# A change to a kernel

A Trainium2 kernel in raw Bass. Each change is traced through the code before it is run; then its result is given, and at the end why.

## The inputs

From the reference program:

~~~python
D_MODEL = 1024
BATCH = 1
SEQ = 256
DEPTH = 2
N_MIXERS = 2
N_GLA_LAYERS = (DEPTH + 1) // 2
N_SB_LAYERS = DEPTH // 2
D_FF = 2816
EPS = 1e-6
GLA_HEADS = 4
GLA_DK = D_MODEL // 2
GLA_DV = D_MODEL
GLA_HK = GLA_DK // GLA_HEADS
GLA_HV = GLA_DV // GLA_HEADS
GLA_GATE_RANK = 16
GLA_GATE_TAU = 16.0
GLA_CHUNK = 64
GLA_IN_COLS = GLA_DK + GLA_DK + GLA_DV + GLA_DV + GLA_GATE_RANK
SB_HEADS = 16
SB_HD = D_MODEL // SB_HEADS
SB_QBLOCK = 128
SB_IN_COLS = 3 * D_MODEL
DEPTH_2 = 1
D_MIX = D_MODEL
D_CONV = D_MIX // 2
D_ATTN = D_MIX - D_CONV
CONV_WIDTH = 3
CONV_GROUPS = 8
HEAD_DIM = 64
V_DIM = 2 * HEAD_DIM
N_HEADS = D_ATTN // V_DIM
Q_WIDTH = N_HEADS * 2 * HEAD_DIM
D_IN = 3 * D_CONV + 2 * Q_WIDTH + N_HEADS * V_DIM
Q_BLOCK = 128
N_EXPERT_GROUPS = 4
EXPERTS_PER_GROUP = 8
TOP_K = 2
D_EXPERT = D_MODEL // 2
_drawn_inputs = setup_inputs
def setup_inputs(seed=0):
    out = dict(first_inputs(seed))
    for name, value in second_inputs(seed + 1).items():
        if name != "x":
            out[name + "_2"] = value
    return out
def setup_inputs(seed=0):
    import zlib
    import numpy as np
    out = dict(_drawn_inputs(seed))
    spreads = {}
    factors = {'conv_out_g_2': 12.511,
     'q_norm_g_2': 4.094,
     'k_norm_g_2': 4.936,
     'lambda_k2_2': 3.907,
     'attn_subln_g_2': 13.408,
     'lambda_q1_2': 2.948,
     'ffn_norm_g_2': 5.352}
    for name, (base, spread) in spreads.items():
        noise = np.random.default_rng([zlib.crc32(name.encode()), seed]).standard_normal(out[name].shape)
        drawn = base * np.exp(spread * noise) if base else spread * noise
        out[name] = __import__('jax').numpy.asarray(drawn.astype(out[name].dtype))
    for name, factor in factors.items():
        out[name] = (out[name] * factor).astype(out[name].dtype)
    return out
~~~

## The kernel

This version passes the check below. Parts that the changes do not touch are left out, as marked.

~~~python
from contextlib import ExitStack
import numpy as np
import concourse.bass as bass
from concourse import mybir
F32 = mybir.dt.float32
F32R = mybir.dt.float32r
I32 = mybir.dt.int32
U32 = mybir.dt.uint32
ALU = mybir.AluOpType
ACT = mybir.ActivationFunctionType
AX = mybir.AxisListType.X
P = 128
TOKENS = 256
TT = TOKENS // P
D = 1024
KD = D // P
EPS = 1e-6
BANK = 512
# ... lines 19 to 32 left out
SB_HEADS, SB_HD = 16, 64
# ... lines 34 to 43 left out
GROUPS, PER_GROUP, EXPERTS = 4, 8, 32
# ... lines 45 to 50 left out
ITEMS = MAX_BATCHES * TILES
# ... lines 52 to 62 left out
def build(nc, t, out):
    ctx = ExitStack()
    with ctx:
        def sb(name, shape, dt=F32):
            return ctx.enter_context(nc.sbuf_tensor(name, shape, dt))
# ... lines 68 to 71 left out
        low = sb("low", [P, RING, SLOT], F32R)
        high = sb("high", [P, RING, SLOT], F32R)
        raw = sb("raw", [P, RING, SLOT])
        scratch = sb("scratch", [P, SCRATCH])
        pair_ring = nc.alloc_sbuf_tensor_at("pair_ring", [P, PAIRS, PAIR], F32, offset=ring_at)
        tables_at = -(-nc.sbuf_base // 32) * 32
# ... lines 78 to 83 stand in the diff
        inner_sb = sb("inner_sb", [P, 2, 2 * CHUNK])
        gate, act_tok = (inner_sb[:, i, :].rearrange("p (a n) -> p a n", a=TT) for i in range(2))
        proj = sb("proj", [P, TT, GLA_COLS])
        extra_pairs = nc.alloc_sbuf_tensor_at("extra_pairs", [P, 2, PAIR], F32, offset=extra_at)
        x = sb("x", [P, TT, D])
        h = sb("h", [P, TT, D])
        gain = sb("gain", [P, 2, D])
        gainT = sb("gainT", [P, 8 * KD])
        mean_sq = sb("mean_sq", [P, TT])
        mean_sq6 = sb("mean_sq6", [P, TT])
        rms = sb("rms", [P, TT])
        rstd = sb("rstd", [P, TT])
# ... lines 96 to 98 left out
        ident = sb("ident", [P, P])
        ones = sb("ones", [P, TOKENS])
        suffix = sb("suffix", [P, P])
        strict = sb("strict", [P, P])
        causal = sb("causal", [P, P])
        levels = sb("levels", [P, len(LEVELS), P])
        wgk2 = sb("wgk2", [GLA_RANK, GLA_HEADS * GLA_K])
        bgk = sb("bgk", [P, GLA_HEADS])
        gla_gain = sb("gla_gain", [P, GLA_V])
        gkw = sb("gkw", [P, KD, GLA_RANK])
# ... lines 109 to 116 stand in the diff
            def take(self, n):
                self.at += n
                assert self.at <= SCRATCH, self.at
                return scratch[:, self.at - n:self.at]
        psum = ctx.enter_context(nc.psum_tensor("psum", [P, 8, BANK], F32))
        def banks(a, n=1):
            return psum[:, a:a + n, :].rearrange("p b n -> p (b n)")
# ... lines 124 to 127 left out
        BLOCK = [banks(4, 2), banks(6, 2)]
# ... lines 129 to 136 left out
        pool_step, dve_step, act_step = sem("pool_step"), sem("dve_step"), sem("act_step")
        x_loaded = [sem("x_loaded0"), sem("x_loaded1")]
        first_rows_loaded, rows_loaded, rows_turned, gainT_set, gain_loaded = sem("first_rows_loaded"), sem("rows_loaded"), sem("rows_turned"), sem("gainT_set"), sem("gain_loaded")
        small_loaded, mix_loaded = sem("small_loaded"), sem("mix_loaded")
        small_high, small_low = sem("small_high"), sem("small_low")
        x_half, gained, squares, rstd_ready, h_ready = (sem(n) for n in ("x_half", "gained", "squares", "rstd_ready",
# ... lines 143 to 146 left out
        turned, turn_high, turn_low = sem("turned"), sem("turn_high"), sem("turn_low")
# ... lines 148 to 160 left out
        e = {n: sem("moe_" + n) for n in ("logits", "gexp_in", "gexp", "picked", "ranks", "slots", "plan", "tables",
# ... lines 162 to 172 left out
        GAIN_AT = {0: 0, 3: KD, 1: 2 * KD, 4: 3 * KD, 2: 4 * KD, 5: 5 * KD, 7: 6 * KD, 8: 7 * KD}
        TURN_OF_NORM = {0: 0, 1: 1, 2: 3, 3: 4, 4: 5, 5: 7, 7: 8, 8: 10}
# ... lines 175 to 188 left out
        def round_piece(act, p, r=0):
# ... lines 190 to 192 left out
            act.activation(high[:, p % RING, :], raw_of(p), ACT.Copy).then_inc(rounded, 1)
        def split_piece(dve, p, r=0):
            dve.wait_ge(rounded, p + 1 + scales_with(r, 3))
            dve.tensor_tensor(low[:, p % RING, :], raw_of(p), high[:, p % RING, :].bitcast(F32),
                              ALU.subtract).then_inc(split, 1)
# ... lines 198 to 250 left out
        def add_y(dve, k, tt, scale, last_piece):
            for j in range(2):
# ... lines 253 to 257 left out
                dve.scalar_tensor_tensor(x[:, tt, c], Y[tt][:, c], scale, x[:, tt, c], ALU.mult, ALU.add).then_inc(x_half, 1)
                if k == 6:
                    dve.wait_ge(x_half, half_no(6, tt, j) + 1)
                    dve.tensor_tensor(h[:, tt, c], x[:, tt, c], gain[:, 0, c], ALU.mult).then_inc(gained, 1)
        def wait_x(eng, k, tt, j):
            if k == 0:
                eng.wait_ge(x_loaded[tt], 16)
            elif k == 7:
                eng.wait_ge(gained, 2 * tt + j + 1)
            else:
                eng.wait_ge(x_half, half_no(k, tt, j) + 1)
        def mean_act(act, k, tt):
# ... lines 270 to 272 left out
            of, to = {6: (x, mean_sq6), 7: (h, mean_sq)}.get(k, (x, mean_sq))
            act.activation(square[:, :], of[:, tt, :], ACT.Square, scale=float(D) ** -0.5,
                           accum_out=to[:, tt:tt + 1]).then_inc(squares, 1)
        rstd6, of_gained = stat[:, 2:4], stat[:, 4:6]
        def root_act(act, k):
# ... lines 278 to 281 left out
            act.activation(rms[:, :], {6: mean_sq6[:, :], 7: of_gained}.get(k, mean_sq[:, :]), ACT.Sqrt, bias=eps[:, :]).then_inc(roots, 1)
        def rstd_dve(dve, k):
            dve.wait_ge(roots, k + 1)
            dve.reciprocal(rstd[:, :], rms[:, :]).then_inc(rstd_ready, 1)
        def rstd_dve_67(dve, step):
# ... lines 287 to 293 left out
            dve.wait_ge(roots, 8)
            step(dve.reciprocal(rstd[:, :], rms[:, :]))
            dve.tensor_tensor(rstd[:, :], rstd[:, :], rstd6, ALU.mult).then_inc(rstd_ready, 2)
        def have_rstd(eng, k):
            eng.wait_ge(rstd_ready, k + 1)
# ... lines 299 to 312 stand in the diff
            for j in range(2):
                wait_x(pe, k, tt, j)
                for i in range(4):
                    kk = 4 * j + i
                    ins = pe.transpose(banks(X_BANK[tt][j])[:, i * P:(i + 1) * P],
                                       (h if k == 7 else x)[:, tt, kk * P:(kk + 1) * P], ident[:, :])
                ins.then_inc(turned, 1)
        def x_turn_act(act, k, tt, halves=(0, 1)):
            act.wait_ge(gainT_set, 1 if k == 0 else 2)
            for j in halves:
                act.wait_ge(turned, 4 * TURN_OF_NORM[k] + 2 * tt + j + 1)
                for i in range(4):
                    kk = 4 * j + i
                    g_at = GAIN_AT[k] + kk
                    ins = act.activation(hT_high[:, kk, tt * P:(tt + 1) * P], banks(X_BANK[tt][j])[:, i * P:(i + 1) * P],
                                         ACT.Copy, scale=gainT[:, g_at:g_at + 1])
                ins.then_inc(turn_high, 1)
        def x_turn_dve(dve, k, tt, halves=(0, 1)):
            for j in halves:
                dve.wait_ge(turn_high, 4 * TURN_OF_NORM[k] + 2 * tt + j + 1)
                for i in range(4):
                    kk, tok = 4 * j + i, slice(tt * P, (tt + 1) * P)
                    g_at = GAIN_AT[k] + kk
                    ins = dve.scalar_tensor_tensor(hT_low[:, kk, tok], banks(X_BANK[tt][j])[:, i * P:(i + 1) * P],
# ... lines 337 to 343 stand in the diff
            products(0, 0)
            x_turn_pe(pe, k, 1)
            turned_half(pe, k, 0, 1)
            products(1, 0)
            for j in range(2):
# ... lines 349 to 372 left out
        def tail_dve(dve, step, k, first, second, scale, between):
            if k == 7:
                dve.wait_ge(gain_loaded, 32)
# ... lines 376 to 394 left out
        def gate_up_pe(pe, q, half, tt):
            for k in range(4):
                if isinstance(q, int) and q == 0 and tt == 0 and k == 2:
                    pe.wait_ge(split, 1)
                kk, tok = 4 * half + k, slice(tt * P, (tt + 1) * P)
# ... lines 400 to 405 left out
        def gate_up_turned_pe(pe, q, half, c):
# ... lines 407 to 409 left out
            for k in range(4):
                kk = 4 * half + k
                both_parts = hT[:, :, kk * TOKENS:(kk + 1) * TOKENS]
                for i in range(2):
                    w_high, _, to = block(k, i)
                    pe.matmul(to.rearrange("p (o n) -> p o n", o=2), w_high, both_parts, start=kk == 0, stop=False,
                              skip_group_check=True)
            for k in range(4):
                kk = 4 * half + k
                for i in range(2):
                    _, w_low, to = block(k, i)
                    ins = pe.matmul(to[:, 0:TOKENS], w_low, hT_high[:, kk, :], start=False, stop=kk == KD - 1,
                                    skip_group_check=True)
# ... lines 423 to 430 left out
        def down_product(pe, p, tt, k, n, start):
            tok, cols = slice(tt * P, (tt + 1) * P), slice(n * BANK, (n + 1) * BANK)
            return product(pe, Y[tt][:, cols], aT_high[:, k, tok], aT_low[:, k, tok], two_k(high, p)[:, k, cols],
                           two_k(low, p)[:, k, cols], start=start)
        def down_tile(pe, p, tt, start=False):
# ... lines 436 to 448 left out
        def ffn_pe(pe, i, k, k_next):
# ... lines 450 to 485 left out
            if i == 0:
                pe.wait_ge(rows_loaded, 16 * len(gain_rows))
                n = 3 * FIRST_ROWS
                pe.transpose(GAIN_ROWS[:, 0:n], later_gains, ident[0:n, 0:n]).then_inc(rows_turned, 1)
# ... lines 490 to 515 left out
        def gate_act(act, tt, counter, value):
            act.wait_ge(counter, value)
            act.activation(gate[:, tt, :], GU[tt][:, 0:CHUNK], ACT.Silu, scale=rstd[:, tt:tt + 1]).then_inc(gate_ready, 1)
# ... lines 519 to 528 left out
        def ffn_act(act, i, k, k_next, aside=lambda: None):
# ... lines 530 to 533 left out
            def inner_of(tt, number):
                act.wait_ge(a_turned, number)
                act.activation(inner_tile(aT_high, tt), turned_inner(tt), ACT.Copy).then_inc(a_high, 1)
# ... lines 537 to 539 left out
            def block_high_act(n, number):
                act.wait_ge(block_act, number + n)
                act.activation(aT_high[:, n, :], inner_sb[:, n, 0:TOKENS], ACT.Copy).then_inc(block_high, 1)
# ... lines 543 to 577 left out
        def ffn_dve(dve, step, i, k, k_next, early=lambda: None, aside=lambda: None):
            b, done, a_done = FIRST_PIECE[f"ffn{i}"], N_CHUNKS * i, AS * i
            def inner(number):
                dve.wait_ge(a_high, number)
                dve.tensor_tensor(flat(aT_low), FIRST_TURN, flat(aT_high).bitcast(F32), ALU.subtract).then_inc(a_low, 1)
            def inner_of(tt, number):
                dve.wait_ge(a_high, number)
                dve.tensor_tensor(inner_tile(aT_low, tt), turned_inner(tt), inner_tile(aT_high, tt).bitcast(F32),
                                  ALU.subtract).then_inc(a_low, 1)
            def block_sum(n, counter, value, lows):
# ... lines 588 to 590 left out
                parts = BLOCK[n].rearrange("p (w i n) -> p w i n", w=2, i=2)
                dve.tensor_copy(inner_sb[:, n, :].rearrange("p (w n) -> p w n", w=2), parts[:, :, 1, :]).then_inc(low_copied, 1)
            def block_add(n, number):
                dve.wait_ge(low_copied, number + n)
                parts = BLOCK[n].rearrange("p (w i n) -> p w i n", w=2, i=2)
                v = inner_sb[:, n, :].rearrange("p (w n) -> p w n", w=2)
                dve.tensor_tensor(v, parts[:, :, 0, :], v, ALU.add).then_inc(block_summed, 1)
# ... lines 598 to 663 left out
        def in_quarters(pe, name, k_norm, after):
            b, done = FIRST_PIECE[name], IN_DONE[name]
            def quarter(n, half, tt):
# ... lines 667 to 670 left out
                for k in range(4):
                    kk, tok = 4 * half + k, slice(tt * P, (tt + 1) * P)
# ... lines 673 to 683 left out
        def out_pe(pe, name, k_next, front):
            b = FIRST_PIECE[name]
            def one(p, tt, k, n):
                j = p - b
                tok, cols = slice(tt * P, (tt + 1) * P), slice(n * BANK, (n + 1) * BANK)
# ... lines 689 to 704 left out
            last_tile(pe, b + OUT_PIECES - 1, 1, one)
        def out_act(act, name, k_next):
            b = FIRST_PIECE[name]
            round_piece(act, b + 3)
            if k_next == 8:
# ... lines 710 to 716 stand in the diff
            tail_act(act, k_next, b + 4, b + 5, lambda: None)
        def out_dve(dve, name, k_next):
            b = FIRST_PIECE[name]
# ... lines 720 to 729 stand in the diff
        gq = area.take(1024)
        gk = area.take(1024)
        gb = area.take(1024)
        gdiff = area.take(1024)
        geq, gek = square[:, 0:512], square[:, 512:1024]
# ... lines 735 to 747 left out
        G_OUT = [banks(3, 2), banks(5, 2)]
# ... lines 749 to 760 left out
        def gla_pe(pe):
# ... lines 762 to 780 left out
            def logits():
# ... lines 782 to 786 left out
            def k_piece(half):
                q = b + 2 + half
                pe.wait_ge(split, q + 1)
                for hd in range(GLA_HEADS):
                    for k in range(4):
                        kk, cols = 4 * half + k, slice(hd * P, (hd + 1) * P)
# ... lines 793 to 795 left out
            def scores(n):
                B = STEPS[n]
# ... lines 798 to 818 left out
            def outs(tt):
# ... lines 820 to 823 left out
                for hd in range(GLA_HEADS):
                    v = slice(1024 + hd * GLA_V, 1024 + (hd + 1) * GLA_V)
                    diag = of_head(gscore, hd)[:, tt * P:(tt + 1) * P]
                    to = of_head(G_OUT[tt], hd)
                    ins = pe.matmul(to, diag, proj[:, tt, v], start=hd % 2 == 0, stop=tt == 0, skip_group_check=True)
                    if tt:
                        ins = pe.matmul(to, gcross[:, hd * P:(hd + 1) * P], proj[:, 0, v], start=False, stop=True,
                                        skip_group_check=True)
                ins.then_inc(g["out"], 1)
            def quarter(n, half, tt):
# ... lines 834 to 839 left out
                for k in range(4):
                    kk, tok = 4 * half + k, slice(tt * P, (tt + 1) * P)
# ... lines 842 to 847 left out
            def turn_half(tt, j):
                pe.wait_ge(h_ready, H_AT["gla"] + 2 * j + tt + 1)
# ... lines 850 to 852 left out
                ins.then_inc(turned, 1)
# ... lines 854 to 870 left out
            def front(products):
                turn_half(1, 0)
                pe.wait_ge(turn_low, 4 * GLA_TURN + 1)
                products(0, 0)
                pe.wait_ge(turn_low, 4 * GLA_TURN + 2)
# ... lines 876 to 881 left out
                pe.wait_ge(turn_low, 4 * GLA_TURN + 4)
            out_pe(pe, "gla_out", 2, front)
        def gla_act(act, step):
# ... lines 885 to 887 left out
            def copied(n, tt, func):
# ... lines 889 to 893 left out
                act.activation(proj[:, tt, columns("gla_in", n)], in_bank(2 * m + tt), func,
                               scale=rstd[:, tt:tt + 1]).then_inc(in_copied[tt], 1)
# ... lines 896 to 976 left out
        def gla_dve(dve, step):
# ... lines 978 to 1003 left out
            def diff(n):
                B = STEPS[n + 1]
# ... lines 1006 to 1013 left out
            def scaled(n):
                B = STEPS[n + 1]
# ... lines 1016 to 1019 left out
                to = (n + 1) % 2
# ... lines 1021 to 1024 left out
            def keep(n):
# ... lines 1026 to 1028 left out
                B = STEPS[n]
                blocks = 2 * GLA_HEADS
                if B:
                    mask = pairs(levels[:, LEVELS.index(B), :].bitcast(I32), B)[:, :, B:2 * B]
                    mask = mask.rearrange("p (o m) n -> p o m n", o=1).to_broadcast([P, blocks, P // (2 * B), B])
                    to = gscore.rearrange("p (o m n) -> p o m n", o=blocks, n=2 * B)[:, :, :, B:2 * B]
                    src = score_bank(n).rearrange("p (o m n) -> p o m n", o=blocks, n=B)
                else:
                    mask = ident[:, :].bitcast(I32).rearrange("p (o n) -> p o n", o=1).to_broadcast([P, blocks, P])
                    to, src = (v.rearrange("p (b n) -> p b n", n=P) for v in (gscore, score_bank(0)))
# ... lines 1039 to 1222 left out
        def sb_act(act, step):
# ... lines 1224 to 1238 left out
            for n in range(IN_CHUNKS):
# ... lines 1240 to 1250 left out
                act.activation(proj[:, 0, n * BANK:(n + 1) * BANK], banks((2 * n) % 3), ACT.Copy,
                               scale=rstd[:, 0:1]).then_inc(in_copied[0], 1)
# ... lines 1253 to 1303 left out
        HEAD = 3 * P
# ... lines 1305 to 1326 left out
        def by_tile(v):
            return v.rearrange("p (a n) -> p a n", a=TT)
# ... lines 1329 to 1331 left out
        def mix_pe(pe):
# ... lines 1333 to 1336 left out
            def dots(hd):
# ... lines 1338 to 1341 left out
                for c in range(2):
                    rows, dst = slice(DA_HD * c, DA_HD * (c + 1)), banks(dot_banks(hd) + c)
                    pe.matmul(dst[:, 0:P], mqT[rows, at:at + P], mkT[rows, at:at + P], start=True, stop=False,
                              skip_group_check=True)
# ... lines 1346 to 1413 left out
        def mix_act(act, step):
            b, done = FIRST_PIECE["mix_in"], IN_DONE["mix_in"]
            def copies(n):
                act.wait_ge(in_first, done + n + 1)
                act.activation(proj[:, 0, columns("mix_in", n)], banks((2 * n) % 3), ACT.Copy,
                               scale=rstd[:, 0:1]).then_inc(in_copied[0], 1)
                act.wait_ge(used, b + 2 * n + 2)
                act.activation(proj[:, 1, columns("mix_in", n)], banks((2 * n + 1) % 3), ACT.Copy,
                               scale=rstd[:, 1:2]).then_inc(in_copied[1], 1)
# ... lines 1423 to 1506 left out
        def mix_dve(dve, step):
# ... lines 1508 to 1510 left out
            def prepare():
# ... lines 1512 to 1515 left out
                dve.tensor_reduce(lam[:, 0:2], lam_in[:, 0:128].rearrange("p (a n) -> p a n", n=DA_HD), AX,
                                  ALU.add).then_inc(m["lam"], 1)
            def qk_norm(i):
                dve.wait_ge(m["sq"], i + 1)
                sums = stat[:, 16 * i:16 * i + 16]
                dve.tensor_reduce(sums, square[:, :].rearrange("p (a n) -> p a n", n=DA_HD), AX, ALU.add).then_inc(m["sum"], 1)
# ... lines 1522 to 1536 left out
            def weights(hd):
# ... lines 1538 to 1544 left out
                parts = ((0, 0, P), (1, P, HEAD))
# ... lines 1546 to 1570 left out
            def conv_norm():
# ... lines 1572 to 1576 left out
                dve.tensor_reduce(conv_sum, both(XC, D_CONV).rearrange("p a (b n) -> p a b n", n=D_CONV // 8), AX,
                                  ALU.add).then_inc(m["sum"], 1)
# ... lines 1579 to 1582 left out
                dve.tensor_tensor(v, v, r, ALU.mult).then_inc(h_ready, 1)
            def low_half(tt, j, number):
                dve.wait_ge(turn_high, 4 * MIX_TURN + number)
                dve.tensor_tensor(turn_bank(hT_low, tt, j), banks((ATTN_BANK if j else CONV_BANK)[tt]).rearrange(
                    "p (k n) -> p k n", n=P), turn_bank(hT_high, tt, j).bitcast(F32), ALU.subtract).then_inc(turn_low, 1)
# ... lines 1588 to 1621 left out
            for tt in range(TT):
                dve.wait_ge(m["sq"], tt + 4)
                dve.tensor_reduce(out_stat(tt, "sum"),
                                  square[:, tt * D_CONV:(tt + 1) * D_CONV].rearrange("p (a n) -> p a n", n=DA_V), AX,
                                  ALU.add).then_inc(m["sum"], 1)
# ... lines 1627 to 1633 left out
                ins.then_inc(h_ready, 1)
# ... lines 1635 to 1664 left out
        pa = route_tables[:, :]
        taken = [0]
        def take(n, dt=F32):
            taken[0] += n
            assert taken[0] <= 2 * KD * TOKENS
            v = pa[:, taken[0] - n:taken[0]]
# ... lines 1671 to 1677 stand in the diff
        mine = take(TT * EXPERTS)
        top, top_at, pick = take(TT * 8), take(TT * 8, U32), take(TT * 2)
        gap, gap_exp, share = take(TT), take(TT), take(2 * TT)
        takes, takes_any = take(2 * TT * EXPERTS), take(TT * EXPERTS)
        counts, tiles_of = take(3 * EXPERTS), take(3 * EXPERTS)
        count, rank = counts[:, 0:EXPERTS], counts[:, EXPERTS:]
        over, tile_no = tiles_of[:, 0:EXPERTS], tiles_of[:, EXPERTS:]
# ... lines 1685 to 1688 left out
        from_slot, first_slot, too_far = take(2 * TT), take(2 * TT), take(2 * TT)
        over_expert, over_test = take(MAX_OVER * EXPERTS), take(MAX_OVER * EXPERTS)
        batch_over = take(4)
        plan_f, plan = take(1 + ITEMS), take(1 + ITEMS, I32)
        hots, weighed = take(2 * TT * P), take(2 * TT * P)
        picks, shares = take(TT * P), take(TT * P)
        area = Area()
        area.take(PAIRS * PAIR - 3 * RING * SLOT)
        late_pair = area.take(PAIR)
        batch_x = gain[:, 0, :].rearrange("p (k n) -> p k n", n=P)
        batch_y = gain[:, 1, :]
# ... lines 1700 to 1706 stand in the diff
        ITEM_GU, ITEM_AT = banks(6)[:, 0:2 * P], banks(6)[:, 2 * P:3 * P]
        ITEM_Y, SPREAD = banks(7)[:, 0:2 * P], banks(7)[:, 2 * P:4 * P]
        QUARTER = D // TILES
        PER_BATCH = 3 * TILES
        def k_of(v, k):
            return v[:, k * TT:(k + 1) * TT]
# ... lines 1713 to 1726 stand in the diff
                ins = dve.max_index(group_at[:, c], group_top[:, c], group_pad[:, c])
# ... lines 1728 to 1734 stand in the diff
            step(ins)
            for tt in range(TT):
                other = group_other[:, GROUPS * tt:GROUPS * (tt + 1)].rearrange("p (g o) -> p g o", o=1)
                ins = dve.tensor_tensor(mine[:, EXPERTS * tt:EXPERTS * (tt + 1)].rearrange("p (g e) -> p g e", g=GROUPS),
                                        lg[:, tt, GROUPS:].rearrange("p (g e) -> p g e", g=GROUPS),
                                        other.to_broadcast([P, GROUPS, PER_GROUP]), ALU.add)
# ... lines 1741 to 1750 left out
            def for_choices(v, n):
                return v.rearrange("p (o n) -> p o n", o=1).to_broadcast([P, 2 * TT, n])
            step(dve.tensor_tensor(takes.rearrange("p (q n) -> p q n", n=EXPERTS), for_choices(iota[:, 0:EXPERTS], EXPERTS),
                                   of_choices(pick, EXPERTS), ALU.is_equal))
            half = TT * EXPERTS
            dve.tensor_tensor(takes_any, takes[:, 0:half], takes[:, half:], ALU.add).then_inc(e["picked"], 1)
            dve.tensor_tensor(by_tile(group_exp), by_tile(group_pad)[:, :, 0:GROUPS],
# ... lines 1758 to 1764 stand in the diff
                dve.reciprocal(group_gate, group_gate)
# ... lines 1766 to 1771 stand in the diff
                step(dve.tensor_tensor(chosen.rearrange("p (k n) -> p k n", k=2), takes.rearrange("p (k n) -> p k n", k=2),
                                       table.rearrange("p (o n) -> p o n", o=1).to_broadcast([P, 2, half]), ALU.mult))
                step(dve.tensor_reduce(to, chosen.rearrange("p (q n) -> p q n", n=EXPERTS), AX, ALU.add))
            at_choice(RANKS[:, EXPERTS:], place_of)
# ... lines 1776 to 1781 stand in the diff
            step(dve.tensor_scalar(tiles_of, counts, 1.0 / SLOTS, (1.0 - SLOTS) / (2 * SLOTS), ALU.mult, ALU.add))
            step(dve.tensor_scalar(tiles_of, tiles_of, TO_NEAREST, TO_NEAREST, ALU.add, ALU.subtract))
            step(dve.tensor_scalar(over, over, 0.0, None, ALU.max))
            step(dve.tensor_tensor_scan(over_to, ones[:, 0:EXPERTS], over, 0.0, ALU.mult, ALU.add))
            step(dve.tensor_tensor(over_from, over_to, over, ALU.subtract))
            dve.scalar_tensor_tensor(place_in, tile_no, -float(SLOTS), rank, ALU.mult, ALU.add)
            step(dve.tensor_tensor(tile_base, over_from, iota[:, 0:EXPERTS], ALU.subtract))
# ... lines 1789 to 1815 left out
            dve.tensor_copy(plan, plan_f).then_inc(e["plan"], 1)
        def picks_of(dve, i, between=lambda: None):
            if not isinstance(i, int):
                dve.tensor_scalar(from_slot, from_slot, -float(P), None, ALU.add).then_inc(e["pick_parts"], 1)
                dve.wait_ge(e["pick_parts"], i * 3)
                dve.wait_ge(e["x_turned"], i * 2)
            def four(v):
# ... lines 1823 to 1830 stand in the diff
            dve.tensor_tensor(four(weighed), four(hots), each(share), ALU.mult).then_inc(e["pick_parts"], 1)
            dve.wait_ge(e["pick_parts"], i * 3 + 2)
            if not isinstance(i, int):
# ... lines 1834 to 1858 stand in the diff
                                       ((ones[:, 0:P], a[0]), (strict[:, :], a[1])))):
                for i, (lhs, rhs) in enumerate(terms):
                    ins = pe.matmul(RANKS[:, c * EXPERTS:(c + 1) * EXPERTS], lhs, rhs, start=c == 0 and i == 0,
                                    stop=i == len(terms) - 1, skip_group_check=True)
            ins.then_inc(e["ranks"], 1)
# ... lines 1864 to 1892 left out
        def moe_sp(sp):
            sp.wait_ge(h_ready, H_AT["mix"] + 1)
            for i in (PAIRS, PAIRS + 2):
                pair_load(sp, i, 0, i // 3)
            sp.wait_ge(h_ready, H_AT["n8"])
# ... lines 1898 to 1933 left out
        def moe_pe(pe):
            route_pe(pe)
            def turn_batch(b):
                pe.wait_ge(e["picks"], at(b, 1, 1))
                for k in range(KD):
                    for tt in range(TT):
                        ins = pe.matmul(BATCH_X[:, k * P:(k + 1) * P],
                                        h[:, tt, k * P:(k + 1) * P],
                                        picks[:, tt * P:(tt + 1) * P], start=tt == 0, stop=tt == TT - 1,
                                        skip_group_check=True)
# ... lines 1944 to 1950 left out
            def gate_up(j, b):
                for half in range(2):
# ... lines 1953 to 1958 left out
                    for k in range(4):
                        kk = 4 * half + k
                        for c in range(TILES):
                            out_rows = ITEM_GU[c * SLOTS:(c + 1) * SLOTS, :].rearrange("p (w n) -> p w n", w=2)
                            ins = pe.matmul(out_rows, batch_x[:, kk, j * SLOTS:(j + 1) * SLOTS],
                                            w[:, :, k, c * P:(c + 1) * P], start=kk == 0, stop=kk == KD - 1,
                                            skip_group_check=True)
                    ins.then_inc(pair_used, 1)
            def turn_inner(j, b):
                pe.wait_ge(e["act"], at(b, TILES, j + 1))
                pe.transpose(ITEM_AT, item_act, ident[:, :]).then_inc(e["a_turned"], 1)
            def down(j, b):
# ... lines 1971 to 1976 left out
                for c in range(TILES):
                    if c % 2 == 0:
                        half_there(pe, i, b, c // 2)
                    for q in range(TILES):
                        ins = pe.matmul(ITEM_Y[q * SLOTS:(q + 1) * SLOTS, :], item_aT[:, c * SLOTS:(c + 1) * SLOTS],
                                        w[:, c, q * QUARTER:(q + 1) * QUARTER], start=c == 0, stop=c == TILES - 1,
                                        skip_group_check=True)
# ... lines 1984 to 2008 left out
            pe.wait_ge(h_ready, H_AT["n8"] + TT)
# ... lines 2010 to 2015 left out
        def moe_act(act):
# ... lines 2017 to 2026 left out
            def rows(i):
                for half in range(2):
                    c = slice(half * BANK, (half + 1) * BANK)
                    act.wait_ge(e["x_turned"], i * 2 + (half + 1))
                    act.activation(batch_x.rearrange("p k n -> p (k n)")[:, c], BATCH_X[:, c], ACT.Copy).then_inc(e["x_sb"], 1)
# ... lines 2032 to 2049 left out
        def moe_dve(dve, step):
# ... lines 2051 to 2067 left out
            with dve.Fori(0, n + 1) as b:
# ... lines 2069 to 2073 left out
                for tt in range(TT):
                    for j in range(2):
                        c = slice(j * BANK, (j + 1) * BANK)
                        dve.wait_ge(e["scattered"], b * 2 * TT + (2 * tt + j + 1))
                        dve.tensor_tensor(x[:, tt, c], SPREAD_Y[tt][:, c], x[:, tt, c], ALU.add).then_inc(e["added"], 1)
# ... lines 2079 to 2103 left out
        def _(pool):
            n_steps = [0]
            def step(ins):
                n_steps[0] += 1
                ins.then_inc(pool_step, 1)
                pool.wait_ge(pool_step, n_steps[0])
# ... lines 2110 to 2141 left out
            for i, v in enumerate((t["final_norm"], t["ffn_norm_g_2"][0])):
                pool.dma_start(gain[:, i, :], v.partition_broadcast(P)).then_inc(gain_loaded, 16)
# ... lines 2144 to 2148 left out
        def _(act):
            n_steps = [0]
            def step(ins):
                n_steps[0] += 1
                ins.then_inc(act_step, 1)
                act.wait_ge(act_step, n_steps[0])
# ... lines 2155 to 2165 left out
            act.activation(high[:, 0, first_half], raw[:, 0, first_half], ACT.Copy).then_inc(first_rounded, 1)
            x_turn_act(act, 0, 0, (1,))
            act.activation(high[:, 0, SLOT // 2:], raw[:, 0, SLOT // 2:], ACT.Copy).then_inc(rounded, 1)
            round_piece(act, 1)
            x_turn_act(act, 0, 1)
            for tt in range(TT):
                mean_act(act, 0, tt)
# ... lines 2173 to 2179 stand in the diff
            ffn_act(act, 1, 2, 3)
            ffn_act(act, 2, 3, 4)
            sb_act(act, step)
            ffn_act(act, 3, 5, 7)
            mix_act(act, step)
            moe_act(act)
        @block.vector
        def _(dve):
            n_steps = [0]
            def step(ins):
                n_steps[0] += 1
                ins.then_inc(dve_step, 1)
                dve.wait_ge(dve_step, n_steps[0])
            dve.wait_ge(rows_turned, 1)
            dve.tensor_copy(gainT[:, 0:FIRST_ROWS], TURN_A[:, 0:FIRST_ROWS]).then_inc(gainT_set, 1)
# ... lines 2195 to 2198 left out
            dve.tensor_tensor(low[:, 0, first_half], raw[:, 0, first_half], high[:, 0, first_half].bitcast(F32),
                              ALU.subtract).then_inc(first_split, 1)
            x_turn_dve(dve, 0, 0, (1,))
            dve.wait_ge(rounded, 1)
            dve.tensor_tensor(low[:, 0, SLOT // 2:], raw[:, 0, SLOT // 2:], high[:, 0, SLOT // 2:].bitcast(F32),
                              ALU.subtract).then_inc(split, 1)
            split_piece(dve, 1)
            x_turn_dve(dve, 0, 1)
            rstd_dve(dve, 0)
            def later_gains_dve():
                dve.wait_ge(rows_turned, 2)
                dve.tensor_copy(gainT[:, FIRST_ROWS:], GAIN_ROWS[:, 0:3 * FIRST_ROWS]).then_inc(gainT_set, 1)
# ... lines 2211 to 2217 stand in the diff
            ffn_dve(dve, step, 1, 2, 3)
            ffn_dve(dve, step, 2, 3, 4)
            sb_dve(dve, step)
            ffn_dve(dve, step, 3, 5, 7)
            mix_dve(dve, step)
            moe_dve(dve, step)
        @block.tensor
        def _(pe):
            pe.wait_ge(consts, 1)
            def hold_clock(times):
                for _ in range(times):
                    pe.matmul(banks(4)[:, 0:P], ident[:, :], ident[:, :], start=True, stop=True, skip_group_check=True)
# ... lines 2230 to 2232 left out
            pe.transpose(TURN_A[:, 0:FIRST_ROWS], first_gains, ident[0:FIRST_ROWS, 0:FIRST_ROWS]).then_inc(rows_turned, 1)
# ... lines 2234 to 2262 left out
~~~

## The check

Each version is built for the chip and then run in the instruction-level simulator with its race detector on. The run must end, and the outputs must be finite and agree with the reference within bounds. A version can fail by a data race, a semaphore race, a deadlock, NaN or inf, wrong values, a read of memory that it has not written, or a refusal by the build. The simulator fills memory that was never written with NaN and refuses most reads of bytes that still belong to an earlier tile. The race detector takes semaphore waits and drains, with what follows from them, as order. Queue order serves between TensorE's matmuls and transposes, except in the row-tile case below; on another engine it does not order a compute instruction's write after an earlier compute instruction's read, whatever the distance. It also counts as data races, when nothing orders them, two engines on one PSUM bank and 32-partition quadrant, reads included; two matmuls from different row tiles of one tiling mode into one bank and quadrant; and two Pool instructions in which different Q7 cores both read or both write the same 16 partitions, the cores being counted from each operand's start partition. A wait on an engine's compute instruction covers its earlier compute instructions. Most reads of SBUF or PSUM bytes last written under another tensor's name are refused, padding included.

## Change 1, to the kernel above

~~~diff
--- before.py
+++ after.py
@@ -78,6 +78,7 @@
         hT = sb("hT", [P, 2, KD * TOKENS], F32R)
         hT_high, hT_low = (hT[:, i, :].rearrange("p (k n) -> p k n", k=KD) for i in range(2))
         route_tables = nc.alloc_sbuf_tensor_at("route_tables", [P, 2 * KD * TOKENS], F32, offset=tables_at)
+        hT_plain = route_tables[:, 0:KD * TOKENS].rearrange("p (k n) -> p k n", k=KD)
         extra_at = -(-nc.sbuf_base // 32) * 32
         aT_high = sb("aT_high", [P, 2, TOKENS], F32R)
         aT_low = sb("aT_low", [P, 2, TOKENS], F32R)
@@ -109,8 +110,6 @@
         gkw_high = sb("gkw_high", [P, KD, GLA_RANK], F32R)
         gkw_low = sb("gkw_low", [P, KD, GLA_RANK], F32R)
         router = sb("router", [P, KD, GROUPS + EXPERTS])
-        router_parts = sb("router_parts", [P, KD, 2, GROUPS + EXPERTS], F32R)
-        router_high, router_low = router_parts[:, :, 0, :], router_parts[:, :, 1, :]
         class Area:
             def __init__(self):
                 self.at = 0
@@ -299,14 +298,18 @@
         def load_roots(act):
             act.wait_ge(eps_set, 1)
             act.activation(stat[:, 60:61], eps[:, :], ACT.Sqrt)
+        def gained_x(dve, tt):
+            def by_chunk(v):
+                return v.rearrange("p (n k) -> p k n", k=KD)
+            dve.wait_ge(gain_loaded, 32)
+            wait_x(dve, 8, tt, 1)
+            dve.tensor_tensor(h[:, tt, :].rearrange("p (k n) -> p k n", k=KD), by_chunk(x[:, tt, :]), by_chunk(gain[:, 1, :]),
+                              ALU.mult).then_inc(h_ready, 1)
         def normed_x(dve, k, tt):
             dve.wait_ge(gain_loaded, 32)
             have_rstd(dve, k)
             wait_x(dve, k, tt, 1)
-            def by_chunk(v):
-                return v.rearrange("p (n k) -> p k n", k=KD) if k == 8 else v
-            to = h[:, tt, :].rearrange("p (k n) -> p k n", k=KD) if k == 8 else h[:, tt, :]
-            dve.scalar_tensor_tensor(to, by_chunk(x[:, tt, :]), rstd[:, tt:tt + 1], by_chunk(gain[:, 1, :]), ALU.mult,
+            dve.scalar_tensor_tensor(h[:, tt, :], x[:, tt, :], rstd[:, tt:tt + 1], gain[:, 1, :], ALU.mult,
                                      ALU.mult).then_inc(h_ready, 1)
         X_BANK = [(7, 1), (6, 3)]
         def x_turn_pe(pe, k, tt):
@@ -337,7 +340,23 @@
                                                    gainT[:, g_at:g_at + 1], hT_high[:, kk, tok].bitcast(F32), ALU.mult,
                                                    ALU.subtract)
                 ins.then_inc(turn_low, 1)
+        def last_turn_act(act, tt):
+            act.wait_ge(turned, 4 * TURN_OF_NORM[8] + 2 * tt + 1)
+            for kk in range(4):
+                g_at = GAIN_AT[8] + kk
+                ins = act.activation(hT_plain[:, kk, tt * P:(tt + 1) * P], banks(X_BANK[tt][0])[:, kk * P:(kk + 1) * P],
+                                     ACT.Copy, scale=gainT[:, g_at:g_at + 1])
+            ins.then_inc(turn_high, 1)
+        def last_turn_dve(dve, tt):
+            dve.wait_ge(turned, 4 * TURN_OF_NORM[8] + 2 * tt + 2)
+            g_at = GAIN_AT[8] + 4
+            dve.tensor_tensor(hT_plain[:, 4:8, tt * P:(tt + 1) * P], banks(X_BANK[tt][1]).rearrange("p (k n) -> p k n", n=P),
+                              gainT[:, g_at:g_at + 4].rearrange("p (k o) -> p k o", o=1).to_broadcast([P, 4, P]),
+                              ALU.mult).then_inc(turn_low, 1)
         def turned_half(pe, k, tt, j):
+            if k == 8:
+                pe.wait_ge(turn_low if j else turn_high, 4 * TURN_OF_NORM[k] + tt + 1)
+                return
             pe.wait_ge(turn_low, 4 * TURN_OF_NORM[k] + 2 * tt + j + 1)
         def first_products(pe, k, products):
             turned_half(pe, k, 0, 0)
@@ -710,7 +729,7 @@
                 load_roots(act)
                 mean_act(act, 8, 0)
                 for tt in range(TT):
-                    x_turn_act(act, 8, tt)
+                    last_turn_act(act, tt)
                 mean_act(act, 8, 1)
                 root_act(act, 8)
                 return
@@ -720,10 +739,10 @@
             split_piece(dve, b + 3)
             if k_next == 8:
                 add_y(dve, 8, 0, 1.0, b + 3)
-                x_turn_dve(dve, 8, 0)
+                last_turn_dve(dve, 0)
+                gained_x(dve, 0)
                 add_y(dve, 8, 1, 1.0, b + 3)
-                x_turn_dve(dve, 8, 1)
-                rstd_dve(dve, 8)
+                last_turn_dve(dve, 1)
                 return
             tail_dve(dve, None, k_next, b + 4, b + 5, 1.0, lambda: None)
         area = Area()
@@ -1671,7 +1690,6 @@
             return v if dt is F32 else v.bitcast(dt)
         early = levels[:, :, :].rearrange("p a n -> p (a n)")
         iota, group_pad = early[:, 0:P], early[:, P:P + TT * 8]
-        logits = take(TT * (GROUPS + EXPERTS))
         group_top, group_at = take(TT * 8), take(TT * 8, U32)
         group, group_other = take(TT), take(TT * GROUPS)
         group_exp, group_gate = take(TT * GROUPS), take(TT)
@@ -1700,7 +1718,7 @@
         spread = square[:, 0:TOKENS]
         item_gate, item_act, item_aT = (square[:, TOKENS + i * P:TOKENS + (i + 1) * P] for i in range(3))
         ROUTE, RANKS = banks(0), banks(2)[:, 0:3 * EXPERTS]
-        CNT = 2 * TT * (GROUPS + EXPERTS)
+        CNT = TT * (GROUPS + EXPERTS)
         experts = [t[f"w_exp_{n}_2"].rearrange("o g e k n -> (o g e) k n") for n in ("gate", "up", "down")]
         BATCH_X = banks(0, 2)
         SPREAD_Y = [banks(2, 2), banks(4, 2)]
@@ -1713,14 +1731,10 @@
         def route_dve(dve, step):
             dve.wait_ge(e["tables"], 1)
             dve.memset(group_pad, -3e38)
-            normed_x(dve, 8, 0)
             dve.wait_ge(e["logits"], 1)
-            dve.memset(plan_f, 0.0)
             n = GROUPS + EXPERTS
-            parts = ROUTE[:, 0:CNT].rearrange("p (a i n) -> p a i n", a=TT, i=2)
-            lg = by_tile(logits)
-            step(dve.tensor_copy(lg, parts[:, :, 1, :]))
-            step(dve.tensor_tensor(by_tile(group_pad)[:, :, 0:GROUPS], parts[:, :, 0, 0:GROUPS], lg[:, :, 0:GROUPS], ALU.add))
+            lg = ROUTE[:, 0:CNT].rearrange("p (a n) -> p a n", a=TT)
+            step(dve.tensor_copy(by_tile(group_pad)[:, :, 0:GROUPS], lg[:, :, 0:GROUPS]))
             for tt in range(TT):
                 c = slice(8 * tt, 8 * tt + 8)
                 step(dve.max(group_top[:, c], group_pad[:, c]))
@@ -1728,7 +1742,6 @@
             step(ins)
             highest = by_tile(group_top)[:, :, 0:1]
             step(dve.tensor_copy(group, by_tile(group_at)[:, :, 0]))
-            dve.tensor_tensor(lg[:, :, GROUPS:], parts[:, :, 0, GROUPS:], lg[:, :, GROUPS:], ALU.add)
             for tt in range(TT):
                 ins = dve.tensor_scalar(group_other[:, GROUPS * tt:GROUPS * (tt + 1)], iota[:, 0:GROUPS], group[:, tt:tt + 1],
                                         NEG, ALU.not_equal, ALU.mult)
@@ -1758,7 +1771,9 @@
                               highest.to_broadcast([P, TT, GROUPS]), ALU.subtract).then_inc(e["gexp_in"], 1)
             dve.tensor_tensor(gap, by_tile(top)[:, :, 1], by_tile(top)[:, :, 0], ALU.subtract).then_inc(e["gexp_in"], 1)
             dve.tensor_scalar(first_slot, pick, float(SLOTS), None, ALU.mult)
-            normed_x(dve, 8, 1)
+            rstd_dve(dve, 8)
+            gained_x(dve, 1)
+            dve.memset(plan_f, 0.0)
             def shares_of_choices():
                 dve.wait_ge(e["gexp"], 2)
                 step(dve.tensor_reduce(group_gate, by_tile(group_exp), AX, ALU.add))
@@ -1766,6 +1781,7 @@
                 step(dve.tensor_scalar(share[:, 0:TT], gap_exp, 1.0, None, ALU.add))
                 step(dve.reciprocal(share[:, 0:TT], share[:, 0:TT]))
                 step(dve.tensor_tensor(share[:, 0:TT], share[:, 0:TT], group_gate, ALU.mult))
+                step(dve.tensor_tensor(share[:, 0:TT], share[:, 0:TT], rms[:, :], ALU.mult))
                 step(dve.tensor_tensor(share[:, TT:], share[:, 0:TT], gap_exp, ALU.mult))
             dve.wait_ge(e["ranks"], 1)
             def at_choice(table, to):
@@ -1776,6 +1792,7 @@
             dve.tensor_tensor(first_slot, first_slot, place_of, ALU.add)
             step(dve.tensor_scalar(too_far, place_of, SLOTS - 0.5, float(P * SLOTS), ALU.is_gt, ALU.mult))
             step(dve.tensor_tensor(from_slot, first_slot, too_far, ALU.add))
+            have_rstd(dve, 8)
             picks_of(dve, 0, shares_of_choices)
             step(dve.tensor_copy(counts, RANKS))
             step(dve.tensor_scalar(count, count, -1.0, None, ALU.add))
@@ -1823,8 +1840,11 @@
                 return v.rearrange("p (q n) -> p q n", n=P)
             def each(v):
                 return v.rearrange("p (q o) -> p q o", o=1).to_broadcast([P, 2 * TT, P])
-            dve.tensor_tensor(four(hots), iota.rearrange("p (o n) -> p o n", o=1).to_broadcast([P, 2 * TT, P]), each(from_slot),
-                              ALU.is_equal).then_inc(e["pick_parts"], 1)
+            for q in range(2 * TT):
+                tt = q % TT
+                ins = dve.tensor_scalar(hots[:, q * P:(q + 1) * P], iota, from_slot[:, q:q + 1], rstd[:, tt:tt + 1],
+                                        ALU.is_equal, ALU.mult)
+            ins.then_inc(e["pick_parts"], 1)
             dve.wait_ge(e["pick_parts"], i * 3 + 1)
             dve.tensor_tensor(picks, hots[:, 0:TT * P], hots[:, TT * P:], ALU.add).then_inc(e["picks"], 1)
             between()
@@ -1834,25 +1854,20 @@
                 dve.wait_ge(e["shares_turned"], i)
             dve.tensor_tensor(shares, weighed[:, 0:TT * P], weighed[:, TT * P:], ALU.add).then_inc(e["shares"], 1)
         def hold_clock(pe, times):
-            w = router_parts[:, :, :, :].rearrange("p k i n -> p (k i n)")
             for _ in range(times):
-                pe.matmul(banks(7), w[:, 0:P], w[:, 0:BANK], start=True, stop=True, skip_group_check=True)
+                pe.matmul(banks(7)[:, 0:P], ident[:, :], ident[:, :], start=True, stop=True, skip_group_check=True)
         def route_pe(pe):
             n = GROUPS + EXPERTS
             def products(half, tt):
                 for k in range(4 * half, 4 * half + 4):
-                    tok = slice(tt * P, (tt + 1) * P)
-                    pe.matmul(ROUTE[:, tt * 2 * n:(tt + 1) * 2 * n], hT_high[:, k, tok],
-                              router_parts[:, k, :, :].rearrange("p i n -> p (i n)"), start=tt == 0 and k == 0, stop=False,
-                              skip_group_check=True)
-                    ins = pe.matmul(ROUTE[:, tt * 2 * n:tt * 2 * n + n], hT_low[:, k, tok], router_high[:, k, :],
-                                    start=False, stop=False, skip_group_check=True)
+                    ins = pe.matmul(ROUTE[:, tt * n:(tt + 1) * n], hT_plain[:, k, tt * P:(tt + 1) * P], router[:, k, :],
+                                    start=tt == 0 and k == 0, stop=False, skip_group_check=True)
                 if half == 1 and tt == 0:
                     hold_clock(pe, 4)
                 elif half == 1:
                     ins.then_inc(e["logits"], 1)
             first_products(pe, 8, products)
-            hold_clock(pe, 10)
+            hold_clock(pe, 14)
             pe.wait_ge(e["picked"], 1)
             a = [takes_any[:, tt * EXPERTS:(tt + 1) * EXPERTS] for tt in range(TT)]
             for c, terms in enumerate((((ones[:, 0:P], a[0]), (ones[:, 0:P], a[1])), ((strict[:, :], a[0]),),
@@ -2173,7 +2188,6 @@
             root_act(act, 0)
             def small_weights():
                 act.wait_ge(small_loaded, 96)
-                act.activation(router_high, router[:, :, :], ACT.Copy)
                 act.activation(flat(gkw_high), flat(gkw), ACT.Copy).then_inc(small_high, 1)
             ffn_act(act, 0, 0, 1, small_weights)
             gla_act(act, step)
@@ -2211,7 +2225,6 @@
             def small_weights():
                 dve.wait_ge(gainT_set, 2)
                 dve.wait_ge(small_high, 1)
-                dve.tensor_tensor(router_low, router[:, :, :], router_high.bitcast(F32), ALU.subtract)
                 dve.tensor_tensor(flat(gkw_low), flat(gkw), flat(gkw_high).bitcast(F32), ALU.subtract).then_inc(small_low, 1)
             ffn_dve(dve, step, 0, 0, 1, later_gains_dve, small_weights)
             gla_dve(dve, step)
~~~

### Trace

1. Inventory, in diff order.
   - `hT_plain`: F32 view of `route_tables[:, 0:2048]`, over `hT`'s first half.
   - `router_parts` removed, 8*2*36*4 = 2304 bytes per partition freed.
   - `gained_x` writes `h` without `rstd`; `normed_x` loses its k == 8 form.
   - `last_turn_act` and `last_turn_dve` read banks 7, 6 and banks 1, 3; `turn_high` and `turn_low` rise by one per tile; `turned_half` gets a k == 8 branch.
   - `out_act` and `out_dve` call them; `rstd_dve(dve, 8)` moves.
   - `logits` removed; `CNT` becomes 72; `lg` becomes a PSUM view of bank 0.
   - `memset(plan_f)` moves; `share` gains `rms`; `hots` gains `rstd`; `have_rstd` added.
   - `hold_clock` uses `ident`; the router product becomes one F32 matmul; the router splitting goes.

2. Counter values. `TURN_OF_NORM[8]` is 10, so `turned` stands at 40 first. PE adds 41, 42 for tile 0 and 43, 44 for tile 1. `last_turn_act` waits 41 and 43; `last_turn_dve` waits 42 and 44. Each gives one increment per tile, so `turn_high` and `turn_low` each go 41, 42. `turned_half` waits `40 + tt + 1`, with `turn_high` for j = 0 and `turn_low` for j = 1. Those are met by exactly the right half. A later wait on 44 would hang, but no printed line has one.

3. Can the writes to `hT_plain` meet old readers of `hT`? ACT writes chunks 0..3 after PE's transpose has raised `turned` to 41. The preceding mix_out matmuls on the last tile may follow in program order for some pieces, so the order of `out_pe` matters: printed, it ends with `last_tile(...)`, and tile 0's turn for norm 8 is not visible inside it. Tile 0's transposes wait for x halves of tile 0, while tile 1's products read `hT[..., tile 1]`. The new view has layout [k][token], the same as `hT_high`, and tile 0's turn touches only tokens 0..127. Thus its footprint is the former `x_turn_act` footprint in `hT_high`. Tile 1's turn waits `x_half` of tile 1, which follows Y of tile 1. The low half is no longer written. No new overlap arises.

4. Does every byte of `hT_plain` have a writer under `route_tables` before PE reads? ACT covers chunks 0..3 and DVE chunks 4..7, for both tiles. PE products(0, tt) read k 0..3 after `turn_high`; products(1, tt) read k 4..7 after `turn_low`. Complete.

5. The tables of `take` start at offset 0 of the same view. Do they overwrite chunks PE still needs? `group_top` is the first one, written by `dve.max` after `dve.wait_ge(e["logits"], 1)`. That increment rides on the last matmul, k = 7 of tile 1; PE matmuls complete in order. `group_pad` and `iota` lie in `levels`. The moved `memset(plan_f)` is also after the wait. Closed.

6. Operands. `last_turn_dve` has one PSUM input [P, 4, 128] and one SBUF input broadcast with step 0, output 4-byte SBUF: legal for VectorE. Its `gainT` columns were written by DVE and waited by `gainT_set` 2 in `small_weights`. ACT waited for 2 in earlier `x_turn_act` calls. Banks 7 and 6 belong to ACT here and 1 and 3 to DVE, so their reads never share a bank.

7. The router matmul. `hT_plain` and `router` are both F32, output 36 columns at 0 and 36. Start comes only with tile 0, k 0, clearing bank 0's bits; tile 1's columns then find clear bits and overwrite, as the Trainium skill's PSUM page states for groups sharing a bank. Does PE have an order after the `router` DMA? ACT waits `small_loaded` 96 before `small_high`, DVE waits that before `small_low`, and the GLA low parts of `gkw` come from that instruction. The PE wait for it is in left-out lines, but the product on `gkw_low` needs it.

8. `hold_clock(pe, 4)` writes bank 7 after products(1, 0). PE already waited `turn_high` 41, so ACT's read of bank 7 has ended. The final 14 write bank 7 while DVE reads bank 0: distinct banks.

9. `gained_x(dve, 0)` overwrites `h` tile 0 earlier than before. Are old readers done? It follows `last_turn_dve(0)`, whose wait for 42 lies beyond all MIX turns at or below 40, so PE's transposes of `h` are complete. It waits for `gain_loaded` 32 and x's half. The mapping h[k*128+n] = x[8n+k]*gain matches the old by-chunk form. `h_ready` reaches n8+1 earlier; printed SP waits only n8, PE waits n8+2.

10. DVE reads of `lg` in PSUM. `tensor_copy` to `group_pad` is stepped before `max`. `mine` adds `lg` (PSUM) and `other` (SBUF), one PSUM input. The removed add was not stepped on its own, but `step(ins)` still stands before `mine`. PE next writes bank 0 in `turn_batch` after `e["picks"]`, behind these reads.

11. Values. Formerly h carried rstd and hots was 0 or 1. Now h = x*gain, hots = [equal]*rstd of its token, so picks*h restores the normed row. For the spread, weighed = rstd*share*rms; `rstd` is the reciprocal of `rms`, so share returns within rounding. Index q runs 0..3, tt = 0, 1, 0, 1, matching `share[:, 0:TT]` then `share[:, TT:]`. The second choice is derived from the scaled first, so it gets `rms` once. Routing ran on unscaled x*gain before as well, because the k = 8 turn never used `rstd`.

12. Order in `picks_of`. Four `tensor_scalar` instructions, the last increments `pick_parts`; the wait for i*3+1 covers the earlier three. Both pointer scalars are fp32. Trip 0: hots 1, weighed 2. Trip b: from_slot, then 3b+1, 3b+2; the count is unchanged. `have_rstd(dve, 8)` waits 9 before the first use; `rms` was ordered by the `roots` wait of 9 inside `rstd_dve`.

13. The moved `rstd_dve(dve, 8)` now follows both `gexp_in` increments. Does ACT's exponential, which must scale by `rstd`, wait on `rstd_ready`? Its lines (2017 to 2026) are left out. If it leaned only on `gexp_in`, the order would be gone; the printed lines cannot decide. No cycle forms: `root_act(act, 8)` precedes `moe_act`.

14. `memset(plan_f)` precedes many stepped instructions before the plan is formed, so no write pair is left open. `normed_x` for other norms keeps the same operands.

15. Weighing: no printed line yields a fault. The riskiest new access is the table region reused as `hT_plain`, closed by `dve.wait_ge(e["logits"], 1)`. The unseen ACT wait on `rstd` keeps a data race as the main alternative. The forecast is a pass.

Verdict before the run: it passes the check (chance of passing: 74 in 100).

### Result

The version failed with a data race.

~~~text
RaceCondition: Single-core race (core 0)
WRITE(levels) without proper synchronization with prior op WRITE(levels) which is DVE instruction #917, but this WRITE is only synchronized with DVE instructions through #916.
Prior Instruction I-3148 : DVE Memset wait:S[moe_tables]>=1 out=[dt.float32@levels_set+128:[[896, 128], [1, 16]]] mode=Const constant=4284592614 
Current Instruction I-3150 : DVE TensorCopy wait:S[moe_logits]>=1 out=[dt.float32@levels_set+128:[[896, 128], [8, 2], [1, 4]]] in=[dt.float32@psum_set:[[4096, 128], [36, 2], [1, 4]]]  update:S[dve_step]++1
~~~

## Trying a fix

The message names two DVE writes of `levels`: prior I-3148, the `group_pad` memset over 16 columns from 128, and current I-3150, the TensorCopy into columns 128..131 and 136..139. The memset is DVE instruction #917, and the copy is ordered only through #916. Formerly `step(dve.tensor_copy(lg, parts[:, :, 1, :]))` came between: its wait on `dve_step` covered the memset before the add wrote `group_pad`. The change removed that staging copy with `logits`, so the first stepped instruction is now itself the overlapping writer. The wait for `e["logits"]` covers PE, and no printed line makes PE wait for this memset. A repair must complete the memset before the copy. Stepping the memset itself does so and keeps the direct PSUM read. The moved `memset(plan_f)` still has stepped instructions after it.

~~~diff
--- before.py
+++ after.py
@@ -1731,5 +1731,5 @@
         def route_dve(dve, step):
             dve.wait_ge(e["tables"], 1)
-            dve.memset(group_pad, -3e38)
+            step(dve.memset(group_pad, -3e38))
             dve.wait_ge(e["logits"], 1)
             n = GROUPS + EXPERTS
~~~

The memset now raises `dve_step`, and DVE waits for that value before the copy, so the two writes of `group_pad` are ordered. `step` counts its own increments, so later values follow, and the wait depends on DVE alone, so it adds no cycle. The main remaining risk is a hidden second fault: ACT's exponentials likely read `rstd`, whose reciprocal now follows `gexp_in`, and their waits are not printed. A pass is more likely than not. Chance of passing: 80 in 100.

The patched version passed the check.

The run confirms that the missing wait was the only fault the check met; the patched version was not run on a chip. The patch cures it and keeps the change. Completing the memset before the copy was not the only possible repair: a memset limited to `by_tile(group_pad)[:, :, GROUPS:]` would be disjoint from the copy, and the copy's own `dve_step` wait would put it before `max`. The forecast's worry about ACT's exponentials was a guess at left-out lines, and the run reported no fault there.

## Why change 1 failed

The check takes semaphore waits and drains as order; on DVE, queue position alone did not order these two overlapping writes.

For a chip the case is unclear. The Trainium skill's VectorE page reports stale same-engine reads after writes without a semaphore, which is not this pair of writes.

The trace in hindsight. Step 10 stopped short: "`tensor_copy` to `group_pad` is stepped before `max`." That is true, but it looked only forward, at the reader. `dve.memset(group_pad, -3e38)` is printed four lines above the copy with no `step` and no increment. Listing the waits lost with the removed lines leaves `e["logits"]` as the only one between the two. Step 1 recorded "`logits` removed" but not the `step` that went with it. Step 14 checked the moved `plan_f` memset against later writes, yet no step gave the `group_pad` memset the same check. Step 15's "no printed line yields a fault" is therefore false.

Step 13's suspicion about ACT's exponential was not borne out: the patched version passed with the moved `rstd_dve(dve, 8)` in place.

To carry over. When a change deletes an instruction together with its wait, find the earlier reads and writes that this wait ordered. Check that each later access that conflicts with one of them, at least one of the two being a write, is still ordered after it by what the check takes as order, such as another wait or a drain, directly or through other engines.
